# A change to a kernel

A Trainium2 kernel in Tile. Each change is traced through the code before it is run; then its result is given, and at the end why.

## The inputs

From the reference program:

~~~python
D_MODEL = 1024
BATCH = 1
SEQ = 512
DEPTH = 1
DEC_BATCH = 8
DEC_SEQ = 4
PAST_LEN = 1024
PAGE_SIZE = 128
SSM_HEADS = 8
SSM_HEAD_DIM = 64
D_SSM = SSM_HEADS * SSM_HEAD_DIM
SSM_GROUPS = 2
D_STATE = 64
CONV_W = 4
CONV_DIM = D_SSM + 2 * SSM_GROUPS * D_STATE
SSD_CHUNK = 128
NSA_HEADS = 8
NSA_KV_HEADS = 2
HEAD_DIM = 64
D_NSA = NSA_HEADS * HEAD_DIM
KV_DIM = NSA_KV_HEADS * HEAD_DIM
N_KV_PROJ = 6
CMP_STRIDE = 16
CMP_BLOCK = 2 * CMP_STRIDE
CMP_HIDDEN = 128
SEL_BLOCK = 64
SEL_TOP_N = 16
WINDOW = 512
Q_BLOCK = 64
N_BRANCH = 3
ROPE_THETA = 10000.0
D_FF = 2816
D_MIX = D_SSM + D_NSA
IN_SPLITS = (D_SSM, CONV_DIM, SSM_HEADS, D_NSA, N_KV_PROJ * KV_DIM, NSA_HEADS * N_BRANCH)
IN_OFFSETS = tuple(int(v) for v in np.cumsum(IN_SPLITS)[:-1])
D_IN = sum(IN_SPLITS)
ALPHA = (2.0 * DEPTH) ** 0.25
BETA = (8.0 * DEPTH) ** -0.25
LN_EPS = 1e-5
RMS_EPS = 1e-5
NEG_INF = -1e30
kernel_name = "hymba_ssd_nsa_macaron_deepnorm_step"
~~~

The reference program's inputs, by name, type and shape:

~~~text
x_prompt: float32 [1, 512, 1024]
x_sample: float32 [8, 4, 1024]
cache_k_cmp: float32 [1, 80, 128, 2, 64]
cache_v_cmp: float32 [1, 80, 128, 2, 64]
cache_k_slc: float32 [1, 80, 128, 2, 64]
cache_v_slc: float32 [1, 80, 128, 2, 64]
cache_k_win: float32 [1, 8, 512, 2, 64]
cache_v_win: float32 [1, 8, 512, 2, 64]
state_ssm: float32 [1, 8, 8, 64, 64]
state_conv: float32 [1, 8, 3, 768]
page_table: int32 [8, 8]
w_in: float32 [1, 1024, 2592]
b_gate: float32 [1, 24]
conv_w: float32 [1, 4, 768]
conv_b: float32 [1, 768]
dt_bias: float32 [1, 8]
a_log: float32 [1, 8]
d_skip: float32 [1, 8]
ssm_norm_w: float32 [1, 512]
cmp_k_w1: float32 [1, 32, 64, 128]
cmp_k_w2: float32 [1, 128, 64]
cmp_k_pe: float32 [1, 32, 64]
cmp_v_w1: float32 [1, 32, 64, 128]
cmp_v_w2: float32 [1, 128, 64]
cmp_v_pe: float32 [1, 32, 64]
w_out: float32 [1, 1024, 1024]
ln1_g: float32 [1, 1024]
ln1_b: float32 [1, 1024]
ln2_g: float32 [1, 1024]
ln2_b: float32 [1, 1024]
ln3_g: float32 [1, 1024]
ln3_b: float32 [1, 1024]
ffn1_w_gate: float32 [1, 1024, 2816]
ffn1_w_up: float32 [1, 1024, 2816]
ffn1_w_down: float32 [1, 2816, 1024]
ffn2_w_gate: float32 [1, 1024, 2816]
ffn2_w_up: float32 [1, 1024, 2816]
ffn2_w_down: float32 [1, 2816, 1024]
~~~

## The kernel

This version passes the check below. Parts that the changes do not touch are left out, as marked.

~~~python
import math
from contextlib import ExitStack
from itertools import chain
import numpy as np
import concourse.bass as bass
import concourse.tile as tile
from concourse import mybir
from concourse._compat import with_exitstack
import concourse._compat as _compat
def _warn_once_fixed(msg, *args, **kwargs):
    kwargs.pop("level", None)
_compat.warn_once_per_call_stack = _warn_once_fixed
# ... lines 13 to 15 left out
except Exception:
    pass
# ... lines 18 to 25 left out
HT = HP + HS
# ... lines 27 to 32 left out
GELU_C = math.sqrt(2.0 / math.pi)
def _consts():
# ... lines 35 to 38 left out
    c["triu"] = (p[:, None] <= p[None, :])
# ... lines 40 to 42 left out
    same = tok[:, None] // 4 == tok[None, :] // 4
# ... lines 44 to 60 left out
    sel = np.zeros((128, 2, 128))
    for qd in range(2):
        sel[qd * 16 + b_of * 4 + t_of, qd, p] = 1.0
    c["sel"] = sel.reshape(128, 256)
    hh = g_of * 4 + p % 4
    c["hm"] = np.repeat(hh[:, None] == np.arange(8)[None, :], 3, 1)
# ... lines 67 to 71 left out
    for qd in range(2):
        for t in range(4):
            s = qd * 16 + b_of * 4 + t
            cum[s, qd, p] = (t <= l32) & (g8 < 2)
# ... lines 76 to 97 left out
P_COLS = [("g1", 8), ("b1", 8), ("g2", 8), ("b2", 8), ("g3", 8), ("b3", 8), ("cw", 24), ("cb", 6),
# ... lines 99 to 113 left out
class Weights:
    def __init__(self, nc, pool, units, dma):
        self.nc, self.pool, self.units, self.dma, self.n = nc, pool, units, dma, 0
    def get(self, eng=None):
        nc, ap = self.nc, self.units[self.n]
        self.n += 1
        _, nk, m = ap.shape
# ... lines 121 to 128 left out
def step_kernel(ctx, tc, I, O, stop=99):
    nc = tc.nc
    MUL, ADD, SUB, MAX = OP.mult, OP.add, OP.subtract, OP.max
    PS = bass.MemoryType.PSUM
# ... lines 133 to 183 left out
    def gemm(ps, wt, rhs, nk, k0=0, start=True, stop=True, m=128):
        hi, lo = wt
        rh, rl = rhs
        for k in range(nk):
            b = start and k == 0
            e = stop and k == nk - 1
            nc.tensor.matmul(ps, hi[:, k, :m], rh(k0 + k), start=b, stop=False)
            nc.tensor.matmul(ps, hi[:, k, :m], rl(k0 + k), start=False, stop=False)
            nc.tensor.matmul(ps, lo[:, k, :m], rh(k0 + k), start=False, stop=e)
# ... lines 193 to 199 left out
    class Norm:
        def __init__(self, pool, g, b, n, eps, to_x=True):
            self.g, self.b, self.eps, self.to_x = g, b, eps, to_x
            self.n = n
            self.m0 = pool.tile([128, 2, HT], F32, name="ln_m0")
            self.accS = keep.tile([128, 2, HT], F32, name=f"accS{n}", tag="accS")
            self.accQ = keep.tile([128, 2, HT], F32, name=f"accQ{n}", tag="accQ")
            self.y = []
# ... lines 208 to 214 stand in the diff
            last = d == KD - 1
            q = pool.tile([128, 2, HT], F32, name="ln_q", bufs=2)
            if h.start == 0:
                if self.to_x:
                    new_x(d)
                else:
                    self.y.append(keep.tile([128, 2, HT], F32, name=f"y{d}", tag=f"XH{d}"))
            eng = nc.vector if last else nc.gpsimd
            nc.vector.tensor_tensor(s[:, h], s[:, h], self.m0[:, h], op=SUB)
            nc.scalar.activation(q[:, h], s[:, h], AF.Square)
            if self.to_x:
                nc.scalar.activation(XH[d][:, h, :HT], s[:, h], AF.Identity, scale=self.g[:, d:d + 1])
                nc.vector.scalar_tensor_tensor(XL[d][:, h, :HT], s[:, h], self.g[:, d:d + 1],
                                               f32(XH[d])[:, h, :HT], op0=MUL, op1=SUB)
            else:
                nc.vector.tensor_scalar(self.y[d][:, h], s[:, h], self.g[:, d:d + 1], None, op0=MUL)
            for acc, v in ((self.accS, s), (self.accQ, q)):
                if d == 0:
                    nc.vector.tensor_copy(acc[:, h], v[:, h])
                else:
                    eng.tensor_tensor(acc[:, h], v[:, h], acc[:, h], op=ADD)
            if self.to_x and h.start == 0:
                for j, col in enumerate((self.g, self.b)):
                    o = (slice(None), 0, slice(HT + j, HT + j + 1))
                    nc.scalar.activation(XH[d][o], col[:, d:d + 1], AF.Copy)
                    nc.vector.tensor_tensor(XL[d][o], col[:, d:d + 1], f32(XH[d])[o], op=SUB)
        def stats(self, pool, psum, halves=(0, 1), tag="st"):
            if 0 in halves:
# ... lines 243 to 253 stand in the diff
                nc.vector.scalar_tensor_tensor(v[:, 0], pq[:, :HT], 1.0 / D, mq[:, 1], op0=MUL, op1=SUB)
                nc.vector.tensor_scalar(v[:, 0], v[:, 0], 0.0, None, op0=MAX)
                nc.scalar.activation(v[:, 1], v[:, 0], AF.Sqrt, bias=self.eps)
                nc.vector.reciprocal(self.rstd[:, h], v[:, 1])
                nc.vector.scalar_tensor_tensor(self.nmr[:, h], mq[:, 0], -1.0, self.rstd[:, h], op0=MUL, op1=MUL)
        def fold(self, ps, h, cw, out, pool):
            m = cw.shape[0]
            if h == 0:
                nc.vector.tensor_copy(cw, ps[:m, HT:HT + 2])
            t = pool.tile([128, HT], F32, name="fold_t", bufs=2)
            nc.vector.tensor_tensor(t[:m], ps[:m, :HT], self.rstd[:m, h], op=MUL)
# ... lines 265 to 271 left out
    def ffn(pre, post, last):
        with tc.tile_pool(name="ffn", bufs=1) as fp, tc.tile_pool(name="ffn_ps", bufs=1, space=PS) as pp:
            hH = fp.tile([128, KF, 2, HT], F32R, name="hH")
            hL = fp.tile([128, KF, 2, HT], F32R, name="hL")
            with tc.tile_pool(name="ffn_g", bufs=1) as gp:
                for f in range(KF):
                    sg = {}
                    for which in range(2):
                        wt = W.get()
                        cw = gp.tile([128, 2], F32, name="cw", bufs=4)
                        for h in range(2):
                            ps = pp.tile([128, 512], F32, name="mm", bufs=4)
                            rh, rl, n = xcols(h, pre is not None)
                            gemm(ps[:, :n], wt, (rh, rl), KD)
                            if f == 0 and which == 0 and h == 0 and pre is not None:
                                pre.stats(gp, pp)
                            if pre is None:
                                src = ps[:, :HT]
                            else:
                                src = gp.tile([128, HT], F32, name="fold_o", bufs=2)
                                pre.fold(ps, h, cw, src, gp)
                            if which == 0:
                                sg[h] = gp.tile([128, HT], F32, name="sg", bufs=3)
                                if pre is None:
                                    nc.scalar.activation(sg[h], src, AF.Silu)
                                else:
                                    nc.scalar.activation(sg[h], src, AF.Silu, bias=cw[:, 1:2])
                            else:
                                hf = gp.tile([128, HT], F32, name="hf", bufs=2)
                                if pre is None:
                                    nc.vector.tensor_tensor(hf, src, sg[h], op=MUL)
                                else:
                                    nc.vector.scalar_tensor_tensor(hf, src, cw[:, 1:2], sg[h], op0=ADD, op1=MUL)
                                split(hH[:, f, h], hL[:, f, h], hf)
            with tc.tile_pool(name="ffn_d", bufs=1) as dp:
                nrm = Norm(dp, *post, eps4, to_x=not last)
                for d in range(KD):
# ... lines 309 to 313 left out
                    ps = [pp.tile([128, 512], F32, name="mm", bufs=4) for _ in range(2)]
                    wts = [W.get() for _ in range(3)]
                    def down(i, h):
                        gemm(ps[h][:, :HT], wts[i], (lambda k: hH[:, k, h], lambda k: hL[:, k, h]),
                             min(8, KF - 8 * i), 8 * i, start=i == 0, stop=i == 2)
                    def residual(h):
                        nc.vector.scalar_tensor_tensor(t[:, h], t[:, h], 2.0 * ALPHA, ps[h][:, :HT],
                                                       op0=MUL, op1=ADD)
                    if d < KD - 1:
# ... lines 323 to 327 left out
                        if d == 0:
                            nrm.mean0(t, dp, pp)
# ... lines 330 to 353 left out
    n1 = ffn(None, (pcol("g1"), pcol("b1"), 1), False)
# ... lines 355 to 363 left out
    def gelu2(x, pool, n):
        p = x.shape[0]
        a = pool.tile([128, n], F32, name="ge_a", bufs=1)
        nc.scalar.activation(a[:p], x, AF.Square)
        nc.vector.tensor_scalar(a[:p], a[:p], 0.044715, 1.0, op0=MUL, op1=ADD)
        nc.vector.tensor_tensor(a[:p], a[:p], x, op=MUL)
# ... lines 370 to 376 stand in the diff
            for j, (gen, k) in enumerate(parts):
# ... lines 378 to 393 stand in the diff
            S.dta = mp.tile([128, 5, 8], F32, name="dta")
            S.qbd = mp.tile([128, 2, 4, 32], F32, name="qbd")
            S.newk = mp.tile([128, 2, 2, HS], F32, name="newk")
            S.vcat = mp.tile([128, 2, 2, HS], F32, name="vcat")
            S.peb = mp.tile([128, 2], F32, name="peb")
            S.zero = mp.tile([128, 1], F32, name="zero")
            S.kcT = mp.tile([128, 8, 64], F32, name="kcT")
            S.vcS = mp.tile([128, 4, 128], F32, name="vcS")
            S.triu = mp.tile([128, 128], F32, name="triu")
            nc.vector.memset(S.zero, 0.0)
# ... lines 404 to 409 stand in the diff
            cst(vrf[:, 8:9], "sub16")
            nc.vector.tensor_copy(vrf[:, 0:8], S.vrow)
# ... lines 412 to 417 stand in the diff
                S.KcH = ap.tile([128, 2, 32], F32R, name="KcH")
                S.KcL = ap.tile([128, 2, 32], F32R, name="KcL")
                S.V = ap.tile([128, 2, 4, 2, 64], F32, name="V")
                S.Vc = ap.tile([32, 2, 64], F32, name="Vc")
# ... lines 422 to 427 left out
                cst(S.anyc, "anyc")
                nc.vector.tensor_copy(S.idb, ident)
                with ExitStack() as e:
                    gp = pool(e, "mixa")
# ... lines 432 to 444 stand in the diff
            S.z = xp_.tile([128, 4, 2, HT], F32, name="z")
            with ExitStack() as e:
                gp = pool(e, "mixe", side="right")
# ... lines 448 to 454 stand in the diff
            with ExitStack() as e:
                gp = pool(e, "mixf")
                n2 = Norm(gp, pcol("g2"), pcol("b2"), 2, eps1)
                mH = [gp.tile([128, 2, HT], F32R, name=f"mH{k}") for k in range(8)]
                mL = [gp.tile([128, 2, HT], F32R, name=f"mL{k}") for k in range(8)]
                for h in range(2):
                    for k in range(8):
# ... lines 462 to 466 left out
                        else:
                            split(hi, lo, S.om[:, k - 4, h])
                for d in range(KD):
                    t = S.pages.tile([128, 2, HT], F32, name="res0", tag="pg", bufs=6)
                    n1.value(d, t, gp, nc.gpsimd if d % 2 else nc.vector)
# ... lines 472 to 484 stand in the diff
    def proj(n1, gp, pp, out=None, m=128, tag="sc", bufs=3, lo=nc.gpsimd):
        wt = W.get(lo)
        if out is None:
            t = gp.tile([128, 2, HT], F32, name="pj_u", bufs=2)
# ... lines 489 to 495 left out
        for h in range(2):
            ps = pp.tile([128, 512], F32, name="pj", tag=tag, bufs=bufs)
            rh, rl, n = xcols(h, True)
            gemm(ps[:m, :n], wt, (rh, rl), KD, m=m)
            if not n1.extra_done:
                n1.extra_done = True
                n1.stats(gp, pp, tag="tp")
            if h == 0:
                nc.vector.tensor_copy(cw[:m], ps[:m, HT:HT + 2])
                nc.gpsimd.tensor_scalar(base[:m], n1.nmr[:m], cw[:m, 0:1], cw[:m, 1:2], op0=MUL, op1=ADD)
            nc.vector.tensor_tensor(t[:m, h], ps[:m, :HT], n1.rstd[:m, h], op=MUL)
# ... lines 507 to 509 left out
    def proj_kvq(n1, S, gp, pp):
# ... lines 511 to 519 left out
        for name in ("kc", "vc", "q0", "q1", "q2", "q3", "ks", "kw", "vs", "vw"):
            t = IN_TILES.index(name)
            u = proj(n1, gp, pp, lo=nc.vector if name == "kc" else nc.gpsimd)
# ... lines 523 to 548 left out
            elif name in ("vs", "vw"):
                br = int(name == "vw")
                nc.vector.tensor_copy(S.vcat[:, :, br], v[:, :, HP:])
                pt = pp.tile([128, 4, 2, 64], F32, name="tp", bufs=2)
# ... lines 553 to 555 left out
            else:
# ... lines 557 to 571 left out
                if i == 3:
                    proj_gates(n1, S, gp, pp)
    def compress_prompt(S, cT, gp, pp):
        w2 = pcol("w2")
        for kv in range(2):
# ... lines 577 to 579 left out
            ps = pp.tile([128, 2, 128], F32, name="mm", bufs=2)
            for half in range(2):
                gemm(ps[:, half, :66], W.get(nc.gpsimd), (lambda s: cH[:, s], lambda s: cL[:, s]), 8)
# ... lines 583 to 585 left out
            nc.vector.tensor_copy(t, ps[:, 0, 64:66])
            nc.vector.tensor_tensor(S.peb[:, kv:kv + 1], t[:, 0:1], ps[:, 1, 65:66], op=ADD)
            x = gp.tile([128, 2, 32], F32, name="cp_x", bufs=2)
            nc.scalar.activation(x, ps[:, 0, :64].rearrange("p (g n) -> p g n", g=2), AF.Identity,
                                 bias=S.peb[:, kv:kv + 1])
            nc.vector.tensor_tensor(x[:, :, :31], x[:, :, :31],
                                    ps[:, 1, :64].rearrange("p (g n) -> p g n", g=2)[:, :, 1:], op=ADD)
            ge = gelu2(x.rearrange("p g n -> p (g n)"), gp, 64)
            po = pp.tile([128, 512], F32, name="tp", bufs=2)
# ... lines 595 to 612 left out
    def proj_gates(n1, S, gp, pp):
        dgT = proj(n1, gp, pp, m=32)
        dg = gp.tile([128, 5, 32], F32, name="dg")
        nc.gpsimd.memset(dg, 0.0)
        pt = pp.tile([128, 5, 32], F32, name="tp", bufs=2)
# ... lines 618 to 626 left out
        nc.vector.tensor_tensor(e, dg[:, :, 8:32], bg[:, None, :].to_broadcast([128, 5, 24]), op=ADD)
        nc.scalar.activation(e, e, AF.Exp, scale=-1.0)
        nc.vector.tensor_scalar(e, e, 1.0, None, op0=ADD)
        nc.vector.reciprocal(S.G, e)
# ... lines 631 to 634 left out
        nc.vector.tensor_tensor(x, dg[:, :, 0:8], pcol("dtb")[:, None, :].to_broadcast([128, 5, 8]), op=ADD)
# ... lines 636 to 649 left out
        nc.vector.tensor_tensor(S.dt, x, c, op=ADD)
# ... lines 651 to 653 left out
        nc.vector.tensor_tensor(S.dta, S.dt, al[:, None, :].to_broadcast([128, 5, 8]), op=MUL)
    def proj_x(n1, S, gp, pp):
        stc = gp.tile([128, 6, 24], F32, name="stc")
        nc.sync.dma_start(stc, I["stc"])
        half = gp.tile([128, 30], F32, name="cv_half")
        nc.vector.tensor_scalar(half[:, :24], pcol("cw"), 0.5, None, op0=MUL)
        nc.vector.tensor_scalar(half[:, 24:], pcol("cb"), 0.5, None, op0=MUL)
        for i in range(6):
            hp_ = gp.tile([128, 3 + 512], F32, name="hist_p", tag="e", bufs=3)
            hs = gp.tile([128, 8, 7], F32, name="hist_s", bufs=2)
            nc.vector.memset(hp_[:, 0:3], 0.0)
            nc.vector.tensor_copy(hs[:, :, 0:3], stc[:, i].rearrange("p (b k) -> p b k", k=3))
            us = gp.tile([128, 2, HS], F32, name="hist_u", bufs=2)
            proj(n1, gp, pp, ((hp_[:, 3:].rearrange("p (h c) -> p h c", h=2), slice(0, HP)),
                              (us, slice(HP, HT))), tag="mm", bufs=2)
            nc.vector.tensor_copy(hs[:, :, 3:], us.rearrange("p h (b t) -> p (h b) t", t=4))
            nc.sync.dma_start(O["pconv"][:, i], hp_[:, 512:])
            nc.sync.dma_start(O["sconv"][:, i], hs[:, :, 4:])
            accs = ((S.xs[:, i], lambda k: hp_[:, k:k + 512]),
                    (S.xq[:, i].rearrange("p (b t) -> p b t", t=4), lambda k: hs[:, :, k:k + 4]))
            e = gp.tile([128, 2, HT], F32, name="si_e", bufs=1).rearrange("p a b -> p (a b)")
            for (acc, src), n in zip(accs, (512, 32)):
                w = [half[:, i * 4 + k:i * 4 + k + 1] for k in range(4)]
                nc.scalar.activation(acc, src(0), AF.Identity, scale=w[0], bias=half[:, 24 + i:25 + i])
                taps = (1, 2, 3)
                if n == 512:
                    taps = (2, 3)
                    nc.scalar.activation(e[:, :n], src(1), AF.Copy, scale=w[1])
                    padd(acc, acc, e[:, :n])
                for k in taps:
                    nc.vector.scalar_tensor_tensor(acc, src(k), w[k], acc, op0=MUL, op1=ADD)
            e = gp.tile([128, 2, HT], F32, name="si_e", bufs=1).rearrange("p a b -> p (a b)")
            for acc, n in ((S.xs[:, i], 512), (S.xq[:, i], 32)):
                nc.scalar.activation(e[:, :n], acc, AF.Tanh)
                nc.vector.scalar_tensor_tensor(acc, e[:, :n], 1.0, acc, op0=ADD, op1=MUL)
            yield
    def proj_z(n1, S, gp, pp, i):
        z = S.z[:, i]
        proj(n1, gp, pp, ((z, slice(0, HT)),), tag="mm", bufs=2)
# ... lines 693 to 695 left out
    def attend_prompt(S, gp, pp):
        def bank():
            return pp.tile([128, 512], F32, name="sc", bufs=3)
        def turn():
            return pp.tile([128, 512], F32, name="tp", bufs=2)
        def compressed(qt):
            s = bank()[:, 0:256].rearrange("p (h c) -> p h c", h=8)
            nc.tensor.matmul(s, S.idb, S.mk[:, qt][:, None, :].to_broadcast([128, 8, 32]), start=True, stop=False)
# ... lines 704 to 710 left out
            nc.vector.tensor_tensor(p, s, m[:, :, None].to_broadcast([128, 8, 32]), op=SUB)
# ... lines 712 to 714 left out
            nc.vector.tensor_tensor(m, m, S.G[:, qt].rearrange("p (h b) -> p h b", b=3)[:, :, 0], op=MUL)
            if qt == 0:
                nc.vector.tensor_scalar(m, m, S.anyc[:, 0:1], None, op0=MUL)
            pmul(p, p, m[:, :, None].to_broadcast([128, 8, 32]))
            return p
        def probs(qt, h, br):
# ... lines 721 to 735 left out
            nc.vector.tensor_tensor(m[:, 1:2], m[:, 1:2], S.G[:, qt, h * 3 + 1 + br:h * 3 + 2 + br], op=MUL)
            nc.gpsimd.tensor_scalar(p, p, m[:, 1:2], S.zero, op0=MUL, op1=ADD)
            return p
        for qt in range(4):
            pc = compressed(qt)
            n = qt + 1
            for hp in range(4):
                g = hp // 2
                if hp % 2 == 0:
                    pv = pp.tile([128, 4, 128], F32, name="pv", bufs=1)
# ... lines 746 to 750 left out
                def outs(v, t, start=False, stop=False):
                    for hh in range(2):
                        nc.tensor.matmul(pv[hh * 64:hh * 64 + 64, hp % 2], v, t[:, hh], start=start, stop=stop)
# ... lines 754 to 764 left out
                if hp % 2:
                    o = S.om[:, hp - 1:hp + 1, qt // 2, (qt % 2) * 128:(qt % 2) * 128 + 128]
                    nc.scalar.activation(o, pv[:, 0:2], AF.Copy)
                yield
    def ssd(n1, S, gp, pp):
        chunks = ssd_prompt(S, gp, pp)
        yield from ssd_sample(S, gp, pp)
        for c in range(4):
            yield next(chunks)
            proj_z(n1, S, gp, pp, c)
# ... lines 775 to 778 left out
    def ssd_prompt(S, gp, pp):
# ... lines 780 to 783 left out
        ec = None
        for c in range(4):
            xc = S.xs[:, :, c * 128:c * 128 + 128]
            td = gp.tile([128, 8, 128], F32, name="td")
            dc = S.dta[:, c]
# ... lines 789 to 801 stand in the diff
            nc.scalar.activation(bt, pt[:, :128], AF.Copy)
            tail = gp.tile([128, 8], F32, name="tail")
            nc.scalar.activation(tail, pt[:, 128:136], AF.Exp)
# ... lines 805 to 824 stand in the diff
                ec = gp.tile([128, 4, 128], F32, name="ecs", tag="e", bufs=3)
# ... lines 826 to 840 stand in the diff
            if c == 0:
                nc.vector.tensor_copy(state, up)
            else:
                nc.vector.tensor_tensor(state, state, ec[:, :, 127:128].to_broadcast([128, 4, 64]), op=MUL)
# ... lines 845 to 852 stand in the diff
        dsk = pcol("dsk")
        triS = gp.tile([32, 32], F32, name="triS")
        ltS = gp.tile([32, 32], F32, name="ltS")
        oneB = gp.tile([32, 8], F32, name="oneB")
        cumr = gp.tile([32, 256], F32, name="cumr")
        gm = gp.tile([128, 8], F32, name="gm")
        rep = gp.tile([8, 128], F32, name="rep")
        hsel = gp.tile([8, 4], F32, name="hsel")
        for t_, k, rows in ((triS, "triuS", 32), (ltS, "ltS", 32), (oneB, "oneB", 32), (cumr, "cumr", 32),
                            (gm, "gm", 128), (rep, "rep", 8), (hsel, "hsel", 8)):
# ... lines 863 to 875 stand in the diff
        for qd in range(2):
            nc.tensor.matmul(pt[:, 144 + 8 * qd:152 + 8 * qd], cumr[:, qd * 128:qd * 128 + 128], dds,
                             start=True, stop=True)
        bs = gp.tile([32, 2, 64], F32, name="bs")
        nc.vector.tensor_copy(bs, pt[:32, :128].rearrange("p (g n) -> p g n", g=2))
# ... lines 881 to 886 left out
        nc.vector.tensor_tensor(er.rearrange("p q g r -> p q (g r)"), er.rearrange("p q g r -> p q (g r)"),
                                gm[:, None, :].to_broadcast([128, 2, 8]), op=MUL)
        sc = gp.tile([128, 2, 4], F32, name="sc_s")
        nc.vector.tensor_tensor(sc, er[:, :, 0], er[:, :, 1], op=ADD)
        xt = gp.tile([32, 8, 64], F32, name="xt_s", tag="xt")
# ... lines 892 to 912 stand in the diff
        ys = gp.tile([128, 4, 32], F32, name="ys")
        pmul(ys, xq[:, 0:4], dsk[:, :, None].to_broadcast([128, 4, 32]))
        nc.vector.tensor_tensor(ys, ys, y[:, :, :32], op=ADD)
        cbd = gp.tile([128, 8, 32], F32, name="cbd")
        nc.gpsimd.memset(cbd, 0.0)
        for g in range(2):
# ... lines 919 to 934 stand in the diff
                for g in range(2):
                    src = pt[:, rh * 128:rh * 128 + 128].rearrange("p (b x) -> p b x", b=4)[:, :, g * 4:g * 4 + 4]
                    o = ys[:, g * 2 + rh, qd * 16:qd * 16 + 16].rearrange("p (b l) -> p b l", l=4)
                    nc.vector.tensor_tensor(o, o, src, op=ADD)
        nc.vector.tensor_copy(S.xq[:, 0:4], ys)
# ... lines 940 to 946 stand in the diff
        for gr in range(4):
            if gr % 2 == 0:
# ... lines 949 to 957 stand in the diff
            nc.sync.dma_start(O["sssm"][:, gr], h0b)
            yield
    def ssd_norm(S, h, gp, pp):
        zp, zs = S.z[:, :, h, :HP], S.z[:, :, h, HP:]
        nc.vector.tensor_tensor(zp, zp, S.xs[:, 0:4, h * HP:h * HP + HP], op=MUL)
        nc.vector.tensor_tensor(zs, zs, S.xq[:, 0:4, h * HS:h * HS + HS], op=MUL)
        sq = gp.tile([128, 4, HT], F32, name="rm_q", tag="td", bufs=1)
# ... lines 965 to 971 stand in the diff
        nc.vector.tensor_tensor(S.z[:, :, h], S.z[:, :, h], sm[:, None, :].to_broadcast([128, 4, HT]), op=MUL)
    last_page = []
    def page_group(S, src, b):
        with ExitStack() as e:
            if len(last_page) > 8:
                e.enter_context(tc.issue_after(last_page[-5]))
            _, at = nc.values_load_multi_w_load_instructions(
                ptab[0:1, b * 8:b * 8 + 8], engines=(mybir.EngineType.SP,), min_val=0, max_val=NPAGE - 1,
                skip_runtime_bounds_check_because="the table holds numbers of the pool's pages")
        t = S.pages.tile([128, 8, 128], F32, name="pg", bufs=6)
# ... lines 982 to 985 left out
    def compress_sample(S, gp, pp):
        w2 = pcol("w2")
        for kv in range(2):
            wts = [W.get() for half in range(2)]
            for pr in range(4):
# ... lines 991 to 998 left out
                ps = pp.tile([128, 2, 2, 2, 64], F32, name="mm", bufs=2)
                for half in range(2):
                    def cols(t):
                        return lambda s: t[:, :, s].rearrange("p i g n -> p g i n")
                    gemm(ps[:, half].rearrange("p g b n -> p (g b n)"), wts[half], (cols(cH), cols(cL)), 8)
                x = gp.tile([128, 2, 2, 64], F32, name="cs_x", bufs=1)
                nc.scalar.activation(x, ps[:, 0], AF.Identity, bias=S.peb[:, kv:kv + 1])
                nc.vector.tensor_tensor(x[:, :, :, :63], x[:, :, :, :63], ps[:, 1, :, :, 1:], op=ADD)
                ge = gelu2(x.rearrange("p g b n -> p (g b n)"), gp, 256)
                po = pp.tile([128, 512], F32, name="tp", bufs=2)
# ... lines 1009 to 1017 left out
        S.ahead = [page_group(S, I["kslc"], b) for b in range(4)]
    def attend_sample(S, gp, pp):
        cn = {}
        for k, w, rows in (("mnew", 4, 128), ("mwin", 4, 128), ("sel", 256, 32), ("hm", 24, 128), ("bdm", 4, 128),
                           ("jidx", 16, 128), ("bo4", 128, 128)):
# ... lines 1023 to 1045 stand in the diff
                for br in range(2):
                    nc.tensor.matmul(pt[r, 64 + 4 * br:68 + 4 * br], q, S.newk[:, qd, br, b * 4:b * 4 + 4],
                                     start=True, stop=True)
            sn = gp.tile([128, 72], F32, name="as_sn", bufs=2)
            nc.vector.tensor_copy(sn, pt[:, :72])
            p = gp.tile([128, 1028 + 516], F32, name="as_p", bufs=1)
            ps = scores()
            kw = [window("kwin", pr) for pr in range(2)]
            for b in range(4):
                r, q, _ = rows(b)
                nc.tensor.matmul(ps[r], q, kw[b // 2][:, b % 2], start=True, stop=True)
            nc.scalar.activation(p[:, 1028:1540], ps, AF.Copy)
            nc.vector.tensor_tensor(p[:, 1028:1032], p[:, 1028:1032], cn["mwin"], op=ADD)
            nc.vector.tensor_tensor(p[:, 1540:1544], sn[:, 68:72], cn["mnew"], op=ADD)
            yield
            sc = [scores() for part in range(2)]
            for b in range(4):
                r, q, bb = rows(b)
                kt = S.ahead[bb] if bb < 4 else page_group(S, I["kslc"], bb)
                for part in range(2):
                    nc.tensor.matmul(sc[part][r], q, kt[:, part * 4:part * 4 + 4], start=True, stop=True)
            yield
            m = gp.tile([128, 3], F32, name="as_m", bufs=2)
            sm = gp.tile([128, 3], F32, name="as_s", bufs=2)
            pc = gp.tile([128, 2, 64], F32, name="as_pc", bufs=2)
            nc.gpsimd.memset(pc, 0.0)
            nc.vector.reduce_max(m[:, 0:1], sn[:, 0:63], axis=AX.X, negate=True)
            nc.scalar.activation(pc[:, 0, 0:63], sn[:, 0:63], AF.Exp, bias=m[:, 0:1],
# ... lines 1074 to 1080 stand in the diff
            im = gp.tile([128, 16], F32, name="as_im", bufs=2)
            nc.vector.tensor_reduce(im, ic.rearrange("p (j k) -> p j k", k=4), axis=AX.X, op=ADD)
            nc.vector.tensor_tensor(im[:, 1:16], im[:, 1:16], ic[:, 3:63:4], op=ADD)
            mn = gp.tile([128, 2], F32, name="as_mn", bufs=2)
            nc.vector.tensor_reduce(mn[:, 0:1], im[:, 1:15], axis=AX.X, op=OP.min)
            cd = gp.tile([128, 16], F32, name="as_cd", bufs=2)
            nc.vector.tensor_scalar(cd[:, 1:15], im[:, 1:15], mn[:, 0:1], None, op0=OP.is_equal)
            nc.vector.tensor_tensor(cd[:, 1:15], cd[:, 1:15], cn["jidx"][:, 1:15], op=MUL)
            nc.vector.tensor_reduce(mn[:, 1:2], cd[:, 1:15], axis=AX.X, op=MAX)
            nc.vector.tensor_scalar(cd, cn["jidx"], mn[:, 1:2], NEG, op0=OP.is_equal, op1=MUL)
            for part in range(2):
                j = slice(part * 8, part * 8 + 8)
                nc.vector.tensor_tensor(p[:, :1024].rearrange("p (t j s) -> p j s t", j=16, s=8)[:, j],
                                        sc[part].rearrange("p (j s t) -> p j s t", j=8, s=8),
                                        cd[:, j, None, None].to_broadcast([128, 8, 8, 8]), op=ADD)
            nc.vector.tensor_tensor(p[:, 1024:1028], sn[:, 64:68], cn["mnew"], op=ADD)
# ... lines 1097 to 1111 left out
            for br, a in enumerate((1024, 1540)):
                nc.vector.tensor_tensor(pn[:, br], cn["bdm"][:, :, None].to_broadcast([128, 4, 4]),
                                        p[:, a:a + 4][:, None, :].to_broadcast([128, 4, 4]), op=MUL)
            yield
            T = gp.tile([128, 14, 128], F32, name="as_T", bufs=1)
            srcs = [p[:, i * 128:i * 128 + 128] for i in range(8)]
            srcs += [p[:, 1028 + i * 128:1028 + i * 128 + 128] for i in range(4)]
# ... lines 1119 to 1125 stand in the diff
                if a < 12:
                    (nc.scalar.copy if a % 8 else nc.vector.tensor_copy)(T[:, a:a + n], pt[:, :n])
# ... lines 1128 to 1139 stand in the diff
                vt = S.pages.tile([128, 8, 128], F32, name="pg", bufs=6)
                nc.gpsimd.indirect_dma_start(
                    out=vt.rearrange("p a b -> p (a b)"), out_offset=None, in_=I["vslc"],
                    in_offset=bass.IndirectOffsetOnAxis(ap=S.vrow[:, bb:bb + 1], axis=0))
                if b % 2 == 0:
                    vw = window("vwin", b // 2)
                for i in range(8):
                    nc.tensor.matmul(oc[r], T[:, i, r], vt[:, i], start=False, stop=False)
                for i in range(4):
                    nc.tensor.matmul(oc[r], T[:, 8 + i, r], vw[:, b % 2, i * 128:i * 128 + 128], start=False, stop=False)
                k = slice((bb % 2) * 64, (bb % 2) * 64 + 63)
# ... lines 1151 to 1157 stand in the diff
                src = pt[g * 64:g * 64 + 64, 0].rearrange("p (b g t r) -> p b g t r", b=4, g=2, t=4)[:, :, g, :, r]
                dst = S.om[(h % 2) * 64:(h % 2) * 64 + 64, h // 2, qd, HP:].rearrange("p (b t) -> p b t", t=4)
                (nc.scalar.copy if h % 2 else nc.vector.tensor_copy)(dst, src)
            yield
    n2 = mix(n1)
    if stop <= 2:
        return
    ffn(n2, (pcol("g3"), pcol("b3"), 3), True)
# ... lines 1166 to 1171 left out
def _layout(x):
# ... lines 1173 to 1189 left out
    par = dict(cw=x["conv_w"][0].reshape(4, 6, 128).transpose(2, 1, 0).reshape(128, 24), cb=_cols(x["conv_b"][0]),
# ... lines 1191 to 1196 left out
    o["par"] = np.concatenate([par[k] for k, _ in P_COLS], 1)
# ... lines 1198 to 1206 left out
    o["h0a"] = h0.transpose(1, 5, 0, 2, 3, 4).reshape(128, 8, 256)
    o["h0b"] = h0.transpose(3, 4, 1, 2, 0, 5).reshape(128, 4, 8, 64)
# ... lines 1209 to 1214 left out
def _unlay(o):
# ... lines 1216 to 1231 left out
    pm = o["pssm"].reshape(2, 64, 4, 64).transpose(0, 2, 3, 1)
    out.append(pm.reshape(1, 1, 8, 64, 64))
# ... lines 1234 to 1243 left out
    I = {k: nc.dram_tensor(f"in_{k}", a.shape, mybir.dt.from_np(a.dtype), kind="ExternalInput").ap()
         for k, a in arrays.items()}
# ... lines 1246 to 1250 left out
~~~

## The check

Each version is built for the chip and then run in the instruction-level simulator with its race detector on. The run must end, and the outputs must be finite and agree with the reference within bounds. A version can fail by a data race, a semaphore race, a deadlock, NaN or inf, wrong values, a read of memory that it has not written, or a refusal by the build. The simulator fills memory that was never written with NaN and refuses most reads of bytes that still belong to an earlier tile. Tile gives a tile its slot at its first write; tiles of one tag take their slots in the order in which the code first writes them, while other ready work may be reordered; a deadlock over slots is found when the kernel is built.

## Change 1, to the kernel above

~~~diff
--- before.py
+++ after.py
@@ -208,7 +208,7 @@
             self.extra_done = False
         def mean0(self, s, pool, psum, tag="st"):
             for h in range(2):
-                pm = psum.tile([128, 512], F32, name="ln_ps", tag=tag, bufs=2 if tag == "tp" else 1)
+                pm = psum.tile([128, 512], F32, name="ln_ps", tag=tag, bufs=1 if tag == "st" else 2)
                 nc.tensor.matmul(pm[:, :HT], ones, s[:, h], start=True, stop=True)
                 nc.scalar.activation(self.m0[:, h], pm[:, :HT], AF.Copy, scale=1.0 / 128)
         def tile(self, d, s, pool, h=slice(0, 2)):
@@ -243,11 +243,11 @@
                 self.rstd = keep.tile([128, 2, HT], F32, name=f"rstd{self.n}", tag="rstd")
                 self.nmr = keep.tile([128, 2, HT], F32, name=f"nmr{self.n}", tag="nmr")
             for h in halves:
-                pm = psum.tile([128, 512], F32, name="ln_ps", tag=tag, bufs=2 if tag == "tp" else 1)
+                pm = psum.tile([128, 512], F32, name="ln_ps", tag=tag, bufs=1 if tag == "st" else 2)
                 nc.tensor.matmul(pm[:, :HT], ones, self.accS[:, h], start=True, stop=True)
                 mq = pool.tile([128, 2, HT], F32, name="ln_mq", bufs=1)
                 nc.scalar.activation(mq[:, 0], pm[:, :HT], AF.Copy, scale=1.0 / D)
-                pq = psum.tile([128, 512], F32, name="ln_ps2", tag=tag, bufs=2 if tag == "tp" else 1)
+                pq = psum.tile([128, 512], F32, name="ln_ps2", tag=tag, bufs=1 if tag == "st" else 2)
                 nc.tensor.matmul(pq[:, :HT], ones, self.accQ[:, h], start=True, stop=True)
                 v = pool.tile([128, 2, HT], F32, name="ln_v", bufs=1)
                 nc.vector.tensor_tensor(mq[:, 1], mq[:, 0], mq[:, 0], op=MUL)
@@ -370,7 +370,7 @@
         nc.scalar.activation(a[:p], a[:p], AF.Tanh, scale=GELU_C)
         nc.vector.scalar_tensor_tensor(a[:p], a[:p], 1.0, x, op0=ADD, op1=MUL)
         return a
-    def weave(*parts):
+    def weave(*parts, finish=True):
         n = max(k for _, k in parts)
         done = [0] * len(parts)
         for i in range(n):
@@ -378,16 +378,16 @@
                 while done[j] * n < (i + 1) * k:
                     next(gen, None)
                     done[j] += 1
-        for gen, _ in parts:
-            for _ in gen:
-                pass
+        if finish:
+            for gen, _ in parts:
+                for _ in gen:
+                    pass
     def mix(n1):
         class S:
             pass
         def pool(es, name, **kw):
             return es.enter_context(tc.tile_pool(name=name, bufs=1, **kw))
         with ExitStack() as es:
-            pp = pool(es, "mix_ps", space=PS)
             mp = pool(es, "mix")
             S.G = mp.tile([128, 5, 24], F32, name="G")
             S.dt = mp.tile([128, 5, 8], F32, name="dt")
@@ -404,6 +404,7 @@
             nc.gpsimd.memset(S.qbd, 0.0)
             cst(S.triu, "triu")
             S.pages = pool(es, "pages")
+            om_ = pool(es, "mix_o")
             S.vrow = mp.tile([128, 8], I32, name="vrow")
             vrf = mp.tile([128, 9], F32, name="vrf")
             nc.gpsimd.dma_start(S.vrow, I["ptabv"])
@@ -412,6 +413,7 @@
             nc.vector.tensor_scalar(vrf[:, 0:8], vrf[:, 0:8], 16.0, vrf[:, 8:9], op0=MUL, op1=ADD)
             nc.vector.tensor_copy(S.vrow, vrf[:, 0:8])
             with ExitStack() as ea:
+                pp = pool(ea, "mix_ps", space=PS)
                 ap = pool(ea, "att", side="right")
                 S.QS = ap.tile([128, 8, 512], F32R, name="QS")
                 S.K = ap.tile([128, 2, 2, 2, 512], F32R, name="K")
@@ -432,13 +434,13 @@
                     proj_kvq(n1, S, gp, pp)
                 if stop <= 1.2:
                     return
-                op_ = pool(es, "mix_o")
-                S.om = op_.tile([128, 4, 2, HT], F32, name="om")
+                S.om = om_.tile([128, 4, 2, HT], F32, name="om")
                 with ExitStack() as e:
                     gp = pool(e, "mixb")
                     weave((attend_prompt(S, gp, pp), 16), (compress_sample(S, gp, pp), 4))
                 if stop <= 1.3:
                     return
+            pp = pool(es, "mix_ps2", space=PS)
             xp_ = pool(es, "mix_x")
             S.xs = xp_.tile([128, 6, 512], F32, name="xs")
             S.xq = xp_.tile([128, 6, 32], F32, name="xq")
@@ -448,7 +450,7 @@
                 att = attend_sample(S, gp, pp)
                 with ExitStack() as e2:
                     gp2 = pool(e2, "mixc")
-                    weave((proj_x(n1, S, gp2, pp), 6), (att, 5))
+                    weave((proj_x(n1, S, gp2, pp), 7), (att, 5), finish=False)
                     weave((ssd(n1, S, gp2, pp), 10), (att, 7))
             if stop <= 1.5:
                 return
@@ -472,13 +474,13 @@
                     wt = W.get()
                     s = gp.tile([128, 2, HT], F32, name="res", bufs=2)
                     for h in range(2):
-                        ps = pp.tile([128, 512], F32, name="mm", tag="sc", bufs=3)
+                        ps = pp.tile([128, 512], F32, name="mm", tag=("mm", "as")[h], bufs=2)
                         gemm(ps[:, :HT], wt, (lambda k: mH[k][:, h], lambda k: mL[k][:, h]), KD)
                         nc.vector.scalar_tensor_tensor(s[:, h], t[:, h], ALPHA, ps[:, :HT], op0=MUL, op1=ADD)
                         if d == KD - 1:
                             n2.tile(d, s, gp, slice(h, h + 1))
                     if d == 0:
-                        n2.mean0(s, gp, pp, "tp")
+                        n2.mean0(s, gp, pp, "sd")
                     if d < KD - 1:
                         n2.tile(d, s, gp)
         return n2
@@ -789,13 +791,13 @@
             for h in range(8):
                 eng = nc.gpsimd if h % 2 else nc.vector
                 eng.tensor_scalar(td[:, h], S.triu, dc[:, h:h + 1], S.zero, op0=MUL, op1=ADD)
-            pt = pp.tile([128, 512], F32, name="tp", bufs=2)
+            pt = pp.tile([128, 512], F32, name="sd", bufs=2)
             for i in range(4):
                 nc.tensor.transpose(pt[:, i * 128:i * 128 + 128], xc[:, i], ident)
             xdt = gp.tile([128, 8, 64], F32, name="xdt")
             nc.vector.tensor_tensor(xdt, pt.rearrange("p (h d) -> p h d", h=8),
                                     S.dt[:, c][:, :, None].to_broadcast([128, 8, 64]), op=MUL)
-            pt = pp.tile([128, 512], F32, name="tp", bufs=2)
+            pt = pp.tile([128, 512], F32, name="sd", bufs=2)
             nc.tensor.transpose(pt[:, :128], xc[:, 4], ident)
             nc.tensor.matmul(pt[:, 128:136], lt, dc, start=True, stop=True)
             bt = gp.tile([128, 128], F32, name="bt")
@@ -805,20 +807,20 @@
             xt = gp.tile([128, 8, 64], F32, name="xt")
             pmul(xt, xdt, tail[:, :, None].to_broadcast([128, 8, 64]))
             cbm = gp.tile([128, 2, 128], F32, name="cbm")
+            cb = pt[:, 256:512].rearrange("p (g l) -> p g l", g=2)
             for g in range(2):
-                cb = pp.tile([128, 512], F32, name="cb", tag="pv", bufs=1)[:, :128]
                 r = slice(g * 64, g * 64 + 64)
-                nc.tensor.matmul(cb, xc[r, 4], xc[r, 5], start=True, stop=True)
-                nc.vector.tensor_tensor(cbm[:, g], cb, S.triu, op=MUL)
+                nc.tensor.matmul(cb[:, g], xc[r, 4], xc[r, 5], start=True, stop=True)
+            nc.vector.tensor_tensor(cbm, cb, S.triu[:, None, :].to_broadcast([128, 2, 128]), op=MUL)
             w = gp.tile([128, 8, 128], F32, name="wdec")
             for a in range(2):
-                sg = pp.tile([128, 4, 128], F32, name="sg", tag="tp", bufs=2)
+                sg = pp.tile([128, 4, 128], F32, name="sg", tag="sd", bufs=2)
                 nc.tensor.matmul(sg, lt, td[:, a * 4:a * 4 + 4], start=True, stop=True)
                 nc.scalar.activation(w[:, a * 4:a * 4 + 4], sg, AF.Exp)
                 nc.vector.tensor_tensor(w[:, a * 4:a * 4 + 4], w[:, a * 4:a * 4 + 4],
                                         cbm[:, a:a + 1].to_broadcast([128, 4, 128]), op=MUL)
             if c > 0:
-                pe_ = pp.tile([128, 4, 128], F32, name="tp", bufs=2)
+                pe_ = pp.tile([128, 4, 128], F32, name="sd", bufs=2)
                 for g in range(2):
                     nc.tensor.matmul(pe_[g * 64:g * 64 + 64], ones[:, :64], td[:, g * 4:g * 4 + 4],
                                      start=True, stop=True)
@@ -826,15 +828,15 @@
                 nc.scalar.activation(ec, pe_, AF.Exp)
                 cs = gp.tile([128, 4, 128], F32, name="cs", tag="e", bufs=3)
                 pmul(cs, ec, xc[:, 5][:, None, :].to_broadcast([128, 4, 128]))
-            y = [pp.tile([128, 2, 128], F32, name="y", tag="sc", bufs=3) for _ in range(2)]
+            y = pp.tile([128, 2, 2, 128], F32, name="y", bufs=1)
             for h in range(8):
                 g = h // 4
-                o = y[g][(h % 2) * 64:(h % 2) * 64 + 64, (h % 4) // 2]
+                o = y[(h % 2) * 64:(h % 2) * 64 + 64, g, (h % 4) // 2]
                 nc.tensor.matmul(o, xdt[:, h], w[:, h], start=True, stop=c == 0)
                 if c > 0:
                     r = slice(g * 64, g * 64 + 64)
                     nc.tensor.matmul(o, state[r, h % 4], cs[r, h % 4], start=False, stop=True)
-            up = pp.tile([128, 512], F32, name="up", tag="pv", bufs=1)[:, :256].rearrange("p (a b) -> p a b", a=4)
+            up = pp.tile([128, 512], F32, name="up", tag="sd", bufs=2)[:, :256].rearrange("p (a b) -> p a b", a=4)
             for g in range(2):
                 nc.tensor.matmul(up[g * 64:g * 64 + 64], bt[:, g * 64:g * 64 + 64], xt[:, g * 4:g * 4 + 4],
                                  start=True, stop=True)
@@ -845,8 +847,7 @@
                 nc.vector.tensor_tensor(state, state, up, op=ADD)
             t = xc[:, 0:4]
             pmul(t, t, dsk[:, :, None].to_broadcast([128, 4, 128]))
-            for g in range(2):
-                nc.vector.tensor_tensor(t[:, g * 2:g * 2 + 2], t[:, g * 2:g * 2 + 2], y[g], op=ADD)
+            nc.vector.tensor_tensor(t, t, y.rearrange("p g a l -> p (g a) l"), op=ADD)
             yield
         nc.sync.dma_start(O["pssm"], state)
     def ssd_sample(S, gp, pp):
@@ -863,13 +864,13 @@
             cst(t_, k, rows=rows)
         xq = S.xq
         ds_, dds = S.dt[:32, 4], S.dta[:32, 4]
-        pt = pp.tile([128, 512], F32, name="tp", bufs=2)
+        pt = pp.tile([128, 512], F32, name="sd", bufs=2)
         for i in range(4):
             nc.tensor.transpose(pt[:32, i * 128:i * 128 + 128], xq[:, i], ident)
         xd = gp.tile([32, 8, 64], F32, name="xd_s", tag="xdt")
         nc.vector.tensor_tensor(xd, pt[:32].rearrange("p (h d) -> p h d", h=8),
                                 ds_[:, :, None].to_broadcast([32, 8, 64]), op=MUL)
-        pt = pp.tile([128, 512], F32, name="tp", bufs=2)
+        pt = pp.tile([128, 512], F32, name="sd", bufs=2)
         nc.tensor.transpose(pt[:32, :128], xq[:, 4], ident)
         nc.tensor.matmul(pt[:32, 128:136], ltS, dds, start=True, stop=True)
         nc.tensor.matmul(pt[:8, 136:144], dds, oneB, start=True, stop=True)
@@ -892,21 +893,21 @@
         pmul(xt, xd, tl[:, :, None].to_broadcast([32, 8, 64]))
         tds = gp.tile([32, 8, 32], F32, name="td_s", tag="td")
         pmul(tds, triS[:, None, :].to_broadcast([32, 8, 32]), dds[:, :, None].to_broadcast([32, 8, 32]))
-        sg = pp.tile([128, 4, 128], F32, name="sg", tag="tp", bufs=2)
+        sg = pp.tile([128, 4, 128], F32, name="sg", tag="sd", bufs=2)
         sgs = sg[:32].rearrange("p a b -> p (a b)")[:, 0:256]
         nc.tensor.matmul(sgs, ltS, tds, start=True, stop=True)
         cbm = gp.tile([32, 2, 32], F32, name="cbm_s")
+        cb = sg[:32, 2:4, :32]
         for g in range(2):
-            cb = pp.tile([128, 512], F32, name="cb", tag="pv", bufs=1)[:, :128]
             r = slice(g * 64, g * 64 + 64)
-            nc.tensor.matmul(cb[:32, :32], xq[r, 4], xq[r, 5], start=True, stop=True)
-            nc.vector.tensor_tensor(cbm[:, g], cb[:32, :32], triS, op=MUL)
+            nc.tensor.matmul(cb[:, g], xq[r, 4], xq[r, 5], start=True, stop=True)
+        nc.vector.tensor_tensor(cbm, cb, triS[:, None, :].to_broadcast([32, 2, 32]), op=MUL)
         ws = gp.tile([32, 8, 32], F32, name="w_s", tag="wdec")
         nc.scalar.activation(ws.rearrange("p a b -> p (a b)"), sgs, AF.Exp)
         for g in range(2):
             nc.vector.tensor_tensor(ws[:, g * 4:g * 4 + 4], ws[:, g * 4:g * 4 + 4],
                                     cbm[:, g:g + 1].to_broadcast([32, 4, 32]), op=MUL)
-        y = pp.tile([128, 4, 128], F32, name="y", tag="sc", bufs=3)
+        y = pp.tile([128, 4, 128], F32, name="y", bufs=1)
         for h in range(8):
             nc.tensor.matmul(y[(h % 2) * 64:(h % 2) * 64 + 64, h // 2, :32], xd[:, h], ws[:, h],
                              start=True, stop=True)
@@ -919,16 +920,16 @@
             r = slice(g * 64, g * 64 + 64)
             nc.vector.tensor_copy(cbd[r, :, g * 4:g * 4 + 4], xq[r, 5].rearrange("p (b l) -> p b l", l=4))
         for qd in range(2):
-            h0a = S.pages.tile([128, 4, 256], F32, name="h0a", tag="pg", bufs=6)
+            h0a = gp.tile([128, 4, 256], F32, name="h0a", bufs=2)
             nc.sync.dma_start(h0a, I["h0a"][:, qd * 4:qd * 4 + 4])
-            yi = pp.tile([128, 4, 128], F32, name="y", tag="sc", bufs=3)
+            yi = pp.tile([128, 4, 128], F32, name="y", bufs=1)
             for b in range(4):
                 nc.tensor.matmul(yi[b * 32:b * 32 + 32, 0:2], cbd[:, qd * 4 + b], h0a[:, b],
                                  start=True, stop=True)
             yis = gp.tile([128, 4, 64], F32, name="yis", bufs=1)
             nc.vector.tensor_tensor(yis, yi[:, 0:2].rearrange("p a (b d) -> p (a b) d", b=2),
                                     sc[:, qd][:, :, None].to_broadcast([128, 4, 64]), op=MUL)
-            pt = pp.tile([128, 512], F32, name="tp", bufs=2)
+            pt = pp.tile([128, 512], F32, name="sd", bufs=2)
             for rh in range(2):
                 nc.tensor.transpose(pt[:, rh * 128:rh * 128 + 128], yis[:, rh * 2:rh * 2 + 2], ident)
             for rh in range(2):
@@ -940,7 +941,7 @@
         mx = gp.tile([8, 4, 8], F32, name="mx")
         nc.vector.tensor_tensor(mx, hsel[:, :, None].to_broadcast([8, 4, 8]),
                                 ee[:, None, :].to_broadcast([8, 4, 8]), op=MUL)
-        pt = pp.tile([128, 512], F32, name="tp", bufs=2)
+        pt = pp.tile([128, 512], F32, name="sd", bufs=2)
         nc.tensor.matmul(pt[:, :32], rep, mx.rearrange("p a b -> p (a b)"), start=True, stop=True)
         ex = gp.tile([128, 4, 8], F32, name="ex")
         nc.scalar.activation(ex.rearrange("p a b -> p (a b)"), pt[:, :32], AF.Copy)
@@ -949,9 +950,9 @@
                 bx = gp.tile([32, 8, 64], F32, name="bx", tag="xdt")
                 nc.vector.tensor_tensor(bx, oneB[:, :, None].to_broadcast([32, 8, 64]),
                                         bs[:, gr // 2][:, None, :].to_broadcast([32, 8, 64]), op=MUL)
-            u_ = pp.tile([128, 4, 128], F32, name="y", tag="sc", bufs=3)
+            u_ = pp.tile([128, 4, 128], F32, name="sd", bufs=2)
             nc.tensor.matmul(u_, xt[:, gr * 2:gr * 2 + 2], bx, start=True, stop=True)
-            h0b = S.pages.tile([128, 8, 64], F32, name="h0b", tag="pg", bufs=6)
+            h0b = gp.tile([128, 8, 64], F32, name="h0b", bufs=2)
             nc.sync.dma_start(h0b, I["h0b"][:, gr])
             pmul(h0b, h0b, ex[:, gr][:, :, None].to_broadcast([128, 8, 64]))
             nc.vector.tensor_tensor(h0b, h0b, u_.rearrange("p a (b n) -> p (a b) n", b=2), op=ADD)
@@ -965,7 +966,7 @@
         nc.scalar.activation(sq, S.z[:, :, h], AF.Square)
         sm = gp.tile([128, HT], F32, name="rm_s", bufs=1)
         nc.vector.tensor_reduce(sm, sq.rearrange("p i c -> p c i"), axis=AX.X, op=ADD)
-        pm = pp.tile([128, 512], F32, name="tp", bufs=2)
+        pm = pp.tile([128, 512], F32, name="sd", bufs=2)
         nc.tensor.matmul(pm[:, :HT], ones, sm, start=True, stop=True)
         nc.scalar.activation(sm, pm[:, :HT], AF.Sqrt, scale=1.0 / 512, bias=eps4)
         nc.vector.reciprocal(sm, sm)
@@ -1023,23 +1024,22 @@
             cn[k] = gp.tile([rows, w], F32, name="c_" + k)
             cst(cn[k], k, rows=rows)
         for qd in range(2):
-            pt = pp.tile([128, 512], F32, name="tp", bufs=2)
-            nc.tensor.matmul(pt[:, :24], cn["sel"][:, qd * 128:qd * 128 + 128], S.G[:32, 4], start=True, stop=True)
+            pt = pp.tile([128, 512], F32, name="sn", tag="ao", bufs=1)
+            nc.tensor.matmul(pt[:, 72:96], cn["sel"][:, qd * 128:qd * 128 + 128], S.G[:32, 4], start=True, stop=True)
             gt = gp.tile([128, 24], F32, name="as_gt", bufs=2)
-            nc.vector.tensor_tensor(gt, pt[:, :24], cn["hm"], op=MUL)
+            nc.vector.tensor_tensor(gt, pt[:, 72:96], cn["hm"], op=MUL)
             gr = gp.tile([128, 3], F32, name="as_gr", bufs=2)
             nc.vector.tensor_reduce(gr, gt.rearrange("p (h b) -> p b h", b=3), axis=AX.X, op=ADD)
             def rows(b):
                 return slice(b * 32, b * 32 + 32), S.qbd[:, qd, b], qd * 4 + b
             def scores():
-                return pp.tile([128, 512], F32, name="sc", bufs=3)
+                return pp.tile([128, 512], F32, name="as", bufs=2)
             def window(k, pr):
                 t = S.pages.tile([128, 2, 512], F32, name="win", tag="pg", bufs=6)
                 o = slice(qd * 4 + pr * 2, qd * 4 + pr * 2 + 2)
                 nc.sync.dma_start(t, I[k][:, o])
                 nc.scalar.dma_start(O[k][:, o], t)
                 return t
-            pt = pp.tile([128, 512], F32, name="sn", tag="pv", bufs=1)
             for b in range(4):
                 r, q, bb = rows(b)
                 nc.tensor.matmul(pt[r, 0:64], q, S.kcT[:, bb], start=True, stop=True)
@@ -1074,7 +1074,7 @@
                                  accum_out=sm[:, 0:1])
             nc.vector.reciprocal(sm[:, 0:1], sm[:, 0:1])
             nc.vector.tensor_scalar(pc[:, 0], pc[:, 0], sm[:, 0:1], None, op0=MUL)
-            pi = pp.tile([128, 512], F32, name="tp", bufs=2)
+            pi = pp.tile([128, 512], F32, name="pi", tag="ao", bufs=1)
             nc.tensor.matmul(pi[:, :64], cn["bo4"], pc[:, 0], start=True, stop=True)
             ic = gp.tile([128, 64], F32, name="as_ic", bufs=2)
             nc.vector.tensor_copy(ic, pi[:, :64])
@@ -1119,7 +1119,7 @@
             srcs += [pc.rearrange("p a b -> p (a b)"), pn.rearrange("p a b c -> p (a b c)")]
             for a in range(0, 14, 4):
                 n = min(4, 14 - a)
-                pt = pp.tile([128, 4, 128], F32, name="tp", bufs=2)
+                pt = pp.tile([128, 4, 128], F32, name="as", bufs=2)
                 for j in range(n):
                     w = srcs[a + j].shape[1]
                     nc.tensor.transpose(pt[:w, j], srcs[a + j], ident)
@@ -1128,12 +1128,12 @@
                 else:
                     nc.vector.tensor_copy(T[:, 12], pt[:, 0])
                     nc.vector.tensor_copy(T[:32, 13], pt[:32, 1])
-            pt = pp.tile([128, 4, 128], F32, name="tp", bufs=2)
+            pt = pp.tile([128, 4, 128], F32, name="as", bufs=2)
             nc.tensor.transpose(pt[:32, 0], S.vcat[:, qd].rearrange("p a b -> p (a b)"), ident)
             vn = gp.tile([32, 128], F32, name="as_vn", bufs=2)
             nc.vector.tensor_copy(vn, pt[:32, 0])
             yield
-            oc = pp.tile([128, 512], F32, name="o", tag="pv", bufs=1)[:, 0:128]
+            oc = pp.tile([128, 512], F32, name="o", tag="ao", bufs=1)[:, 0:128]
             nc.tensor.matmul(oc, T[:32, 13], vn, start=True, stop=False)
             for b in range(4):
                 r, _, bb = rows(b)
@@ -1151,7 +1151,7 @@
                 nc.tensor.matmul(oc[r], T[k, 12, r], S.vcS[k, bb // 2], start=False, stop=True)
             os_ = gp.tile([128, 128], F32, name="as_o", bufs=2)
             nc.vector.tensor_copy(os_, oc)
-            pt = pp.tile([128, 4, 128], F32, name="tp", bufs=2)
+            pt = pp.tile([128, 4, 128], F32, name="as", bufs=2)
             nc.tensor.transpose(pt[:, 0], os_, ident)
             for h in range(8):
                 g, r = h // 4, h % 4
~~~

### Trace

1. The diff, in order.
 - `mean0`, `stats`: buffer count becomes 1 for tag "st", else 2.
 - `weave`: gains `finish`; with False the generators are not drained.
 - `mix`: pool "mix_ps" moves inside `ea`; "mix_o" opens before "att"; "mix_ps2" opens after `ea`.
 - `proj_x` is weaved with 7 and `finish=False`.
 - mixf: tags ("mm", "as")[h]; `mean0` on "sd".
 - `ssd_prompt`: "tp" becomes "sd"; `cb` becomes columns 256:512 of `pt`, both g in one tile; `y` becomes one tile for both g; `up` goes to "sd".
 - `ssd_sample`: "sd"; `cb` lives in `sg[:32, 2:4, :32]`; `y`, `yi` on tag "y", one buffer; `h0a`, `h0b` move to `gp`.
 - `ssd_norm`: "sd".
 - `attend_sample`: "sn", "pi", "o" on tag "ao"; scores and transposes on "as"; gates in columns 72:96.

2. Do the banks fit? First pool: "sc" 3, "tp" 2, "pv" 1, "mm" 2 make 8. Second pool: "mm" 2, "as" 2, "sd" 2, "ao" 1, "y" 1 make 8. Each tile is at most 512 fp32, one bank. `proj` calls `n1.stats(..., tag="tp")` only while `not n1.extra_done`; the ten projections of `proj_kvq` in the first pool have set it, so "tp" is not asked for in the second pool by that line. `n2.stats` runs in `ffn` with "st", one buffer beside four "mm". The count closes at 8.

3. Does `weave` drop work? Parts (7, 5): n = 7. At i = 0 `proj_x` steps once and `att` once (0 < 5, then 7 < 5 is false); at i = 6 `proj_x` has 7 steps, `att` 5. `proj_x` yields 6 times, so step 7 exhausts it. `att` carries on in the second weave, which has `finish=True` and drains it. Closed by that default.

4. Can "ao" with one buffer lock up? Per `qd`: `pt` "sn" is written by the gate matmul and the score matmuls, and last read by `nc.vector.tensor_copy(sn, pt[:, :72])`. `pi` is written later and read by the copy to `ic`; `oc` is written later still and read into `os_`. Every reader stands before the next tile's first write, so each release is reachable. Columns 0:64, 64:72 and 72:96 are disjoint single matmuls with start and stop, so a cleared bit costs nothing. Closed.

5. Can "as" with two lock up? `ps` is read by the Copy into `p`; `sc[0]` and `sc[1]` then hold both slots until the add with `cd`, which depends on `pi` in "ao", not on "as". The four transposes, the `vn` tile and the last `pt` follow those adds. No cycle.

6. "sd" with two, "y" with one. In a prompt chunk: pt1 (read by `xdt`), pt2 (read by `bt`, `tail`, `cbm`), sg0 takes pt1's slot, sg1 pt2's, then `pe_`, then `up`. The `cbm` read precedes sg0 in the code, so sg1's wait ends. `y` is read at the end of each chunk, before the next chunk's. In `ssd_sample` `y` is read by the add to `ys` before `yi`, and `yi` by `yis` before the next trip. No cycle.

7. SBUF. "mix_o" adds 4·2·272·4 = 8704 bytes beside mixa if HT is 272, and `h0a`, `h0b` add 8192 + 4096 in mixc. The totals rest on left-out lines, so no sum can be formed. The new tiles are written by their own DMA before they are read.

8. Now the merged banks. Prompt `cb`: `nc.tensor.matmul(cb[:, g], xc[r, 4], xc[r, 5], start=True, stop=True)` with `r = slice(g * 64, g * 64 + 64)`. For g = 0 both operands start at partition 0 with K = 64; for g = 1 at partition 64. These are two row tiles of the array. Outputs: all 128 partitions, columns 256:384 and 384:512 of the same `pt`, thus the same bank and the same four quadrants. Does something order the two? Before, each g took a fresh "pv" tile with one buffer, so the g = 1 matmul waited until VectorE had read g = 0. That wait left with the block; the single `cbm` multiply now follows both. Both matmuls are on TensorE, with no other instruction written between them.

9. Is queue order enough? The Trainium skill's PSUM page says different row tiles must not access one bank at the same time, that software must synchronise them, and that two TensorE writes from different row tiles of one tiling mode into one bank × quadrant raise the collision error. Its TensorE page says matmuls on distinct row groups run concurrently, starting about 4 ns apart. Tile leaves two TensorE instructions with queue order only. So g = 1 starts streaming its 128 columns while g = 0 is still streaming its own, both into one bank. Disjoint columns do not help, since the bank is the unit. Nothing closes this.

10. The sample part comes earlier in the run and has the same shape: `nc.tensor.matmul(cb[:, g], xq[r, 4], xq[r, 5], ...)` into `sg[:32, 2:4, :32]`, g = 0 on rows 0–63, g = 1 on rows 64–127, both on output partitions 0–31 of one bank. `sgs`, K = 32 from partition 0, is in that bank too and issues just before. The old "pv" tile serialised the two g here as well.

11. Prompt `y`, c > 0: `state[r, h % 4]` with g = 0 and g = 1 now writes one bank, where before each g had its own. Between h = 3's and h = 4's row-tiled matmuls stands `xdt[:, 4]` with K = 128, which uses all rows, so in the written order the two are not adjacent. Each group starts and ends before the next begins, so cleared bits spoil no sum. This is likely the lesser exposure.

12. Weighing: tags, counts, slot order and the generators close; SBUF space is open but unsupported as a fault. The first fault met is the pair of unordered TensorE writes from row tiles 0 and 64 into one bank, first in `ssd_sample`, then in every prompt chunk. The two are adjacent in the code and ordered only by the queue. The forecast is a PSUM bank conflict reported as a race.

Verdict before the run: it fails with a data race (chance of passing: 17 in 100).

### Result

The version failed with a data race.

~~~text
PsumBankConflict: PSUM bank conflict (core 0): PE WRITE(sg_8775) and the earlier PE WRITE(sg_8775) both use PSUM bank 5, partitions 0-31, and nothing orders them: the earlier instruction is PE instruction #5320 and engine PE is only synchronized with PE instructions through #5312. PSUM collision: two Tensor Engine matmuls from different row tiles (stationary operands at SBUF partitions 0 and 64, tiling mode 64x32) write the same PSUM bank quadrant (partitions 0-31 and 0-31) without ordering. The PE array runs different row tiles of one tiling mode concurrently; on trn2 this is NRT error 1004 (PSUM_COLLISION) at 4 or more fp32 columns per matmul and silently wrong sums at 1-2 columns.
Prior Instruction I-8778 :  PE Matmult out=[dt.float32@sg_8775_set+256:[[512, 32], [1, 32]]] in=[dt.float32@xq_7979_set+160:[[192, 64], [1, 32]], dt.float32@xq_7979_set+128:[[192, 64], [1, 32]]] start_tensor_calc=True stop_tensor_calc=True tile_size=(64, 32) tile_position=(0, 0) 
Current Instruction I-8779 :  PE Matmult out=[dt.float32@sg_8775_set+384:[[512, 32], [1, 32]]] in=[dt.float32@xq_7979_set+12448:[[192, 64], [1, 32]], dt.float32@xq_7979_set+12416:[[192, 64], [1, 32]]] start_tensor_calc=True stop_tensor_calc=True tile_size=(64, 32) tile_position=(64, 0)  update:S[PE_49]+=2
~~~

## Trying a fix

Steps 9 and 10 found it: I-8778 and I-8779 are the two `cb` matmuls in `ssd_sample`, tile positions (0, 0) and (64, 0), both into `sg_8775`. Each needs a VectorE read between them. Prompt `cb` and step 11's `y` need the same.

~~~diff
--- before.py
+++ after.py
@@ -812,5 +812,5 @@
                 r = slice(g * 64, g * 64 + 64)
                 nc.tensor.matmul(cb[:, g], xc[r, 4], xc[r, 5], start=True, stop=True)
-            nc.vector.tensor_tensor(cbm, cb, S.triu[:, None, :].to_broadcast([128, 2, 128]), op=MUL)
+                nc.vector.tensor_tensor(cbm[:, g], cb[:, g], S.triu, op=MUL)
             w = gp.tile([128, 8, 128], F32, name="wdec")
             for a in range(2):
@@ -829,4 +829,6 @@
                 cs = gp.tile([128, 4, 128], F32, name="cs", tag="e", bufs=3)
                 pmul(cs, ec, xc[:, 5][:, None, :].to_broadcast([128, 4, 128]))
+            t = xc[:, 0:4]
+            pmul(t, t, dsk[:, :, None].to_broadcast([128, 4, 128]))
             y = pp.tile([128, 2, 2, 128], F32, name="y", bufs=1)
             for h in range(8):
@@ -837,4 +839,6 @@
                     r = slice(g * 64, g * 64 + 64)
                     nc.tensor.matmul(o, state[r, h % 4], cs[r, h % 4], start=False, stop=True)
+                if h % 4 == 3:
+                    nc.vector.tensor_tensor(t[:, g * 2:g * 2 + 2], t[:, g * 2:g * 2 + 2], y[:, g], op=ADD)
             up = pp.tile([128, 512], F32, name="up", tag="sd", bufs=2)[:, :256].rearrange("p (a b) -> p a b", a=4)
             for g in range(2):
@@ -846,7 +850,4 @@
                 nc.vector.tensor_tensor(state, state, ec[:, :, 127:128].to_broadcast([128, 4, 64]), op=MUL)
                 nc.vector.tensor_tensor(state, state, up, op=ADD)
-            t = xc[:, 0:4]
-            pmul(t, t, dsk[:, :, None].to_broadcast([128, 4, 128]))
-            nc.vector.tensor_tensor(t, t, y.rearrange("p g a l -> p (g a) l"), op=ADD)
             yield
         nc.sync.dma_start(O["pssm"], state)
@@ -902,5 +903,5 @@
             r = slice(g * 64, g * 64 + 64)
             nc.tensor.matmul(cb[:, g], xq[r, 4], xq[r, 5], start=True, stop=True)
-        nc.vector.tensor_tensor(cbm, cb, triS[:, None, :].to_broadcast([32, 2, 32]), op=MUL)
+            nc.vector.tensor_tensor(cbm[:, g], cb[:, g], triS, op=MUL)
         ws = gp.tile([32, 8, 32], F32, name="w_s", tag="wdec")
         nc.scalar.activation(ws.rearrange("p a b -> p (a b)"), sgs, AF.Exp)
~~~

Tile orders TensorE and VectorE accesses to one bank of a tile even at disjoint columns, so each g = 1 matmul waits for the g = 0 read, and that read waits for the g = 0 matmuls. No bank or SBUF byte is added, and `t` is scaled only after the transposes read it. Left-out lines may hide a later fault, but a pass is likely. Chance of passing: 85 in 100.

The patched version passed the check.

The run confirms that a VectorE read between the g = 0 and g = 1 `cb` matmuls removes the conflict; the patched version was not run on a chip. It cures the fault and adds no bank. It gives up the joint `cbm` multiplies and the joint `y` add. "`y` need the same" is not proven: no run tested that hunk alone. By the rule below, separate banks would also serve `cb`, so a VectorE read is not the only cure.

## Why change 1 failed

The deciding rule is in the Trainium skill's PSUM page: different row tiles of one tiling mode may not write one bank × quadrant at once, and software must order them. Tile adds nothing beyond queue order between two TensorE accesses to one bank of a tile. Before the change, the fresh one-buffer "pv" tile for each g supplied that order.

A chip would meet the fault too: the skill page records error 1004 at four or more fp32 columns per matmul, and these write 32.

The trace in hindsight. The forecast before the first run was right. Step 10 names the reported pair; steps 8 and 9 give the rule that decides it, on the prompt twin.

Steps 4 to 6 found no cycle over slots, and the build, which would have found one, let the version through to the run. Step 7 left space open, since its totals rest on left-out lines; the failing version got through the build into the run, so space did not stop it.

The prompt pair of step 8 was not reported by the failing run. The patched version orders it, and also orders prompt `y`, the lesser exposure of step 11, by g; whether that was needed was not tested.

To carry over. When PSUM tiles are merged to save banks, check whether matmuls whose operands start at different partitions, such as 0 and 64 with K = 64, now write one bank × quadrant with only TensorE queue order between them.
